# A change to a kernel

A Trainium2 kernel in raw Bass. Each change is traced through the code before it is run; then its result is given, and at the end why.

## The inputs

From the reference program:

~~~python
D_MODEL = 1024
BATCH = 1
SEQ = 512
DEPTH = 1
HEAD_DIM = 64
SWA_Q_HEADS = 8
SWA_KV_HEADS = 2
SWA_WINDOW = 128
FOX_HEADS = 8
BLOCK = 128
ROPE_THETA = 10000.0
N_EXPERTS = 32
TOP_K = 4
D_FF_EXPERT = D_MODEL
SWIGLU_LIMIT = 7.0
SWIGLU_ALPHA = 1.702
EPS = 1e-6
NEG = -1e30
ATTN_SCALE = HEAD_DIM ** -0.5
SWA_Q_W = SWA_Q_HEADS * HEAD_DIM
SWA_KV_W = SWA_KV_HEADS * HEAD_DIM
FOX_W = FOX_HEADS * HEAD_DIM
IN_SPLITS = (SWA_Q_W, SWA_KV_W, SWA_KV_W, FOX_W, FOX_W, FOX_W, FOX_HEADS, 2 * D_MODEL)
IN_W = SWA_Q_W + 2 * SWA_KV_W + 3 * FOX_W + FOX_HEADS + 2 * D_MODEL
kernel_name = "hybrid_swa_sink_fox_moe_block"
_drawn_inputs = setup_inputs
def setup_inputs(seed: int = 0) -> dict:
    key = jax.random.key(seed)
    ks = jax.random.split(key, 24)
    f32 = jnp.float32
    def nrm(k, shape, scale):
        return jax.random.normal(k, shape, f32) * scale
    L = DEPTH
    return {
        "x": nrm(ks[0], (BATCH, SEQ, D_MODEL), 1.0),
        "positions": (jnp.arange(SEQ, dtype=jnp.int32)[None, :]
                      + jax.random.randint(ks[1], (BATCH, 1), 0, 4096, dtype=jnp.int32)),
        "norm1_g": 1.0 + nrm(ks[2], (L, D_MODEL), 0.02),
        "w_in": nrm(ks[3], (L, D_MODEL, IN_W), D_MODEL ** -0.5),
        "b_forget": 3.0 + nrm(ks[4], (L, FOX_HEADS), 0.5),
        "b_gate": nrm(ks[5], (L, 2 * D_MODEL), 0.02),
        "q_norm_swa": 1.0 + nrm(ks[6], (L, HEAD_DIM), 0.02),
        "k_norm_swa": 1.0 + nrm(ks[7], (L, HEAD_DIM), 0.02),
        "sinks": nrm(ks[8], (L, SWA_Q_HEADS), 0.5),
        "q_norm_fox": 1.0 + nrm(ks[9], (L, HEAD_DIM), 0.02),
        "k_norm_fox": 1.0 + nrm(ks[10], (L, HEAD_DIM), 0.02),
        "w_o_swa": nrm(ks[11], (L, SWA_Q_W, D_MODEL), SWA_Q_W ** -0.5),
        "w_o_fox": nrm(ks[12], (L, FOX_W, D_MODEL), FOX_W ** -0.5),
        "w_out": nrm(ks[13], (L, D_MODEL, D_MODEL), D_MODEL ** -0.5),
        "norm2_g": 1.0 + nrm(ks[14], (L, D_MODEL), 0.02),
        "w_router": nrm(ks[15], (L, D_MODEL, N_EXPERTS), D_MODEL ** -0.5),
        "b_router": nrm(ks[16], (L, N_EXPERTS), 0.01),
        "w_gate_up": nrm(ks[17], (L, N_EXPERTS, D_MODEL, 2 * D_FF_EXPERT), D_MODEL ** -0.5),
        "b_gate_up": nrm(ks[18], (L, N_EXPERTS, 2 * D_FF_EXPERT), 0.01),
        "w_down": nrm(ks[19], (L, N_EXPERTS, D_FF_EXPERT, D_MODEL), D_FF_EXPERT ** -0.5),
        "b_down": nrm(ks[20], (L, N_EXPERTS, D_MODEL), 0.01),
    }
def setup_inputs(seed=0):
    import zlib
    import numpy as np
    out = dict(_drawn_inputs(seed))
    spreads = {}
    factors = {'b_gate': 4.408,
     'q_norm_swa': 3.457,
     'k_norm_swa': 3.969,
     'sinks': 31.057,
     'k_norm_fox': 3.563,
     'b_gate_up': 8.0,
     'b_down': 8.0}
    for name, (base, spread) in spreads.items():
        noise = np.random.default_rng([zlib.crc32(name.encode()), seed]).standard_normal(out[name].shape)
        drawn = base * np.exp(spread * noise) if base else spread * noise
        out[name] = __import__('jax').numpy.asarray(drawn.astype(out[name].dtype))
    for name, factor in factors.items():
        out[name] = (out[name] * factor).astype(out[name].dtype)
    return out
~~~

## The kernel

This version passes the check below. Parts that the changes do not touch are left out, as marked.

~~~python
from contextlib import ExitStack
import numpy as np
import concourse.bass as bass
from concourse import mybir
F32 = mybir.dt.float32
F32R = mybir.dt.float32r
BF16 = mybir.dt.bfloat16
I32 = mybir.dt.int32
ALU = mybir.AluOpType
ACT = mybir.ActivationFunctionType
AX = mybir.AxisListType
P = 128
HD = 64
ROPE_THETA = 10000.0
TOP_K = 4
LIMIT = 7.0
ALPHA = 1.702
EPS = 1e-6
NEG = -1e30
SCALE = HD ** -0.5
GW = 256
SLOTS = 96
MAGIC = 12582912.0
TWO_PI = 2.0 * np.pi
# ... lines 25 to 27 left out
def bc(ap, axis, n):
    new = ap.unsqueeze(axis)
    shape = list(new.shape)
    shape[axis] = n
    return new.broadcast_to(shape)
def hybrid_block(nc, x, positions, norm1_g, w_in, b_forget, b_gate, q_norm_swa, k_norm_swa, sinks,
                 q_norm_fox, k_norm_fox, w_o_swa, w_o_fox, w_out, norm2_g, w_router, b_router,
                 w_gate_up, b_gate_up, w_down, b_down, out):
    T, D = x.shape[1:]
    NB, KD = T // P, D // P
    HF = b_forget.shape[1]
    HQ = sinks.shape[1]
    QW, FW = HQ * HD, HF * HD
    KV = (w_in.shape[2] - QW - 3 * FW - HF - 2 * D) // (2 * HD)
    KVW = KV * HD
    QKV = QW + 2 * KVW + 3 * FW
    E, F = w_gate_up.shape[1], w_down.shape[2]
    F2 = 2 * F
    assert (NB, KD, HQ, HF, KV, E, F, QKV) == (4, 8, 8, 8, 2, 32, 1024, 2304)
    KA, VA, QF = QW, QW + KVW, QW + 2 * KVW
    KF, VF = QF + FW, QF + 2 * FW
    FL, GATE = QKV, QKV + HF
    SWA_H, FOX_H = HQ + KV, 2 * HF
    N_QKV, N_GATE, N_O, N_OUT = QKV // GW, 2 * D // GW, D // GW, D // GW
    G_GATE, G_O = N_QKV, N_QKV + N_GATE
    G_OUT = G_O + N_O
    G_END = G_OUT + N_OUT
    MAX_EXTRA = T * TOP_K // SLOTS
    LEVELS = -(-T // SLOTS) - 1
    ITEMS = E + MAX_EXTRA + 1
    N_AT, LAST_AT = 63, 62
# ... lines 59 to 63 left out
    with ExitStack() as ctx:
# ... lines 65 to 67 left out
            def __init__(self, size):
                self.start, self.end = Region.top, Region.top + size
                self.at = self.start
                Region.top = self.end
                assert self.end <= nc.sbuf_usable_end, (self.end, nc.sbuf_usable_end)
            def rewind(self, offset=0):
                self.at = self.start + offset
            def put(self, name, shape, dt=F32):
                size = int(np.prod(shape[1:])) * (2 if dt == BF16 else 4)
                t = nc.alloc_sbuf_tensor_at(name, shape, dt, offset=self.at)
                self.at += (size + 31) // 32 * 32
                assert self.at <= self.end, (name, self.at - self.end)
                return t
        K = 1024
# ... lines 82 to 94 left out
        o_tok = hold.put("o_tok", [P, NB, QW + FW])
# ... lines 96 to 111 left out
        x_tok = xreg.put("x_tok", [P, NB, D])
# ... lines 113 to 122 left out
        oT_h = r1.put("oT_h", [P, KD, T], F32R)
        oT_l = r1.put("oT_l", [P, KD, T], F32R)
# ... lines 125 to 142 left out
        zero_rows = r2.put("zero_rows", [SLOTS, D])
        r2.at -= D * 4
        gu_tok = r2.put("gu_tok", [SLOTS, 2, F // 2])
        c_hi = work.put("c_hi", [P, T], F32R)
# ... lines 147 to 171 left out
        HN = SWA_H + FOX_H
        ident = const.put("ident", [P, P])
# ... lines 174 to 187 left out
        c_rows = const.put("c_rows", [P, T], F32R)
# ... lines 189 to 235 left out
        ps = ctx.enter_context(nc.psum_tensor("ps", [P, 8, 512], F32))
# ... lines 237 to 239 left out
        h2_dram = nc.dram_tensor("h2_dram", (T, D), F32, kind="Internal").ap()
        acc_dram = nc.dram_tensor("acc_dram", (T + SLOTS, D), F32, kind="Internal").ap()
        BIG = 8.0 * T
# ... lines 243 to 249 left out
        def sem(name):
            return ctx.enter_context(nc.semaphore(name))
# ... lines 252 to 263 left out
        split_hi, split_lo = sem("split_hi"), sem("split_lo")
        group_done, group_out = sem("group_done"), sem("group_out")
# ... lines 266 to 268 left out
        lf_ready, c_ps, c_hi_ready, c_ready = sem("lf_ready"), sem("c_ps"), sem("c_hi_ready"), sem("c_ready")
# ... lines 270 to 274 left out
        snk_in, snk_exp, o_out = sem("snk_in"), sem("snk_exp"), sem("o_out")
        oT_ps, oT_hi, oT_ready = sem("oT_ps"), sem("oT_hi"), sem("oT_ready")
# ... lines 277 to 281 left out
        logits_ps, r_shifted, r_exp, picked = sem("logits_ps"), sem("r_shifted"), sem("r_exp"), sem("picked")
        place_ps, gates_ready, gateT_ps, gateT_ready = (sem("place_ps"), sem("gates_ready"), sem("gateT_ps"),
                                                        sem("gateT_ready"))
        bdn_ps, bdn_out, acc_set = sem("bdn_ps"), sem("bdn_out"), sem("acc_set")
        items_ready, zero_ready = sem("items_ready"), sem("zero_ready")
        sel_ready, list_ps, idx_ready, xg_in = sem("sel_ready"), sem("list_ps"), sem("idx_ready"), sem("xg_in")
        xT_ps, xT_ready = sem("xT_ps"), sem("xT_ready")
        gu_used = [sem(f"gu_used{k}") for k in range(KD)]
# ... lines 290 to 300 left out
        def gu_chunk(k):
            return gu_head[:, k, :] if k < 6 else gu_tail[:, k - 6, :]
        def split_columns(chunk):
            return chunk.rearrange("p (a b n) -> p a b n", a=2, b=2)[:, :, 1, :]
        def gu_low(k):
            return split_columns(gu_head_l[:, k, :] if k < 6 else gu_tail_l[:, k - 6, :])
        units = [(c, b, h) for c in range(NB) for b in (0, 1) for h in range(8)]
        NU = len(units)
        QKT = [(s, j) for s in range(4) for j in range((HQ // 2, KV, HF // 2, HF // 2)[s])]
        QKT_BANK = (4, 5, 2, 3)
        def width(n):
            c, fox, _ = units[n]
            return (c + 1) * P if fox else min(c + 1, 2) * P
# ... lines 314 to 347 left out
            def load_gu(e, k):
                src = w_gu_v[e, k] if isinstance(e, int) else w_gu_v[bass.ds(e, 1), k].rearrange("a p n -> (a p) n")
                sp.dma_start(gu_chunk(k), src).then_inc(gu_in[k], 16)
            def load_dn(e, j):
                src = w_dn_v[e, j] if isinstance(e, int) else w_dn_v[bass.ds(e, 1), j].rearrange("a p k n -> (a p) k n")
                sp.dma_start(wdn[:, j, :, :], src).then_inc(dn_in[j], 16)
# ... lines 354 to 393 left out
        def _(pool):
            steps = [0]
            def then(ins):
                steps[0] += 1
                ins.then_inc(pool_step, 1)
                pool.wait_ge(pool_step, steps[0])
# ... lines 400 to 431 left out
            g.tensor_scalar(spare[:, :], tok_f[:, 0:1], float(T), None, ALU.add).then_inc(consts, 1)
            pool.wait_ge(var_ready, 1)
            g.tensor_tensor(rstd[:, 0, :], ssq[:, 0, :], minus_half[:, 0, 0:NB], ALU.pow).then_inc(rstd_ready, 1)
            for c in range(NB):
                pool.wait_ge(hs_var, c + 1)
                g.tensor_tensor(hs_r[:, c, :], hs_sum[:, c, :], minus_half[:, c, :], ALU.pow).then_inc(hs_rstd, 1)
            pool.wait_ge(group_done, G_END)
            g.memset(zero_rows[:, :], 0.0).then_inc(zero_ready, 1)
            pool.wait_ge(var_ready, 2)
            g.tensor_tensor(rstd[:, 1, :], ssq[:, 1, :], minus_half[:, 0, 0:NB], ALU.pow).then_inc(rstd_ready, 1)
            def gather():
                g.indirect_dma_start(out=xg[:, :], out_offset=None, in_=h2_dram[:, :],
                                     in_offset=bass.IndirectOffsetOnAxis(ap=idx_g[:, :], axis=0)).then_inc(xg_in, 16)
            def add_rows(n, column):
                pool.wait_ge(consts, 1)
                pool.wait_ge(y_ready, n + 1)
                g.tensor_copy(idx_s[:, :], idx_all[:, column]).then_inc(idx_s_ready, 1)
                pool.wait_ge(acc_set, 32)
                pool.wait_ge(idx_s_ready, n)
                g.indirect_dma_start(out=acc_dram[:, :],
                                     out_offset=bass.IndirectOffsetOnAxis(ap=idx_s[:, :], axis=0),
                                     in_=ysb[:, :], in_offset=None, compute_op=ALU.add).then_inc(added, 16)
                pool.wait_ge(added, n * 16)
                pool.sem_inc(y_free, 1)
            pool.sem_inc(y_free, 1)
            pool.wait_ge(h2_stored, 16 * NB)
            pool.wait_ge(idx_ready, 1)
            gather()
            pool.wait_ge(idx_ready, 2)
            pool.wait_ge(xT_ps, 1)
            gather()
            pool.wait_ge(items_ready, 1)
            n_items = pool.value_load(items[0:1, N_AT:N_AT + 1], min_val=E, max_val=E + MAX_EXTRA)
            with pool.Fori(1, n_items) as i:
                pool.wait_ge(idx_ready, i + 2)
                pool.wait_ge(xT_ps, i + 1)
                pool.sem_inc(turn, 1)
                gather()
# ... lines 470 to 472 left out
        def _(act):
# ... lines 474 to 478 left out
            for c in range(NB):
                act.wait_ge(x_in[c], 16)
                sc.activation(hn_tok[:, c, :], x_tok[:, c, :], ACT.Square,
                              accum_out=ssq[:, 0, c:c + 1]).then_inc(squared, 1)
            def split_high(g):
                act.wait_ge(stage_in[g % 2], stage_waits[g])
                if g >= 2:
                    act.wait_ge(group_done, g - 1)
                sc.copy(st_h[:, g % 2], st_w[:, g % 2]).then_inc(split_hi, 1)
            split_high(0)
            act.wait_ge(wfl_in, 16)
            act.wait_ge(consts, 1)
            sc.copy(wfl_hl[:, :, 0:32], wfl[:, :, :]).then_inc(wfl_hi, 1)
            split_high(1)
            act.wait_ge(vcol_ready, 1)
            for k in range(KD):
                act.wait_ge(hT_ps, k + 1)
                sc.activation(hT_h[:, k, :], ps[:, k % 4, :], ACT.Identity,
                              scale=vcol[:, k:k + 1]).then_inc(hT_hi, 1)
            for g in range(G_GATE):
                if g >= 1:
                    split_high(g + 1)
                act.wait_ge(group_done, g + 1)
                sc.copy(tok[:, :, g * GW:(g + 1) * GW],
                        ps[:, g % 2 * 2:g % 2 * 2 + 2, :].rearrange("p b (c n) -> p (b c) n", c=2)).then_inc(group_out, 1)
            for g in range(G_GATE, G_O):
                c = g - G_GATE
                split_high(g + 1)
                if c < NB:
                    act.wait_ge(group_out, G_GATE)
                    if c >= 1:
                        act.wait_ge(sq_read, c)
                    sc.activation(sq[:, 0:SWA_H * HD], tok[:, c, 0:SWA_H * HD], ACT.Square)
                    sc.activation(sq[:, SWA_H * HD:], tok[:, c, QF:QF + FOX_H * HD], ACT.Square).then_inc(heads_sq, 1)
                if c == 0:
                    act.wait_ge(ang_ready, 1)
                    sc.activation(sin_t[:, :, :], ang[:, :, :], ACT.Sin)
                    sc.activation(cos_t[:, :, :], ang[:, :, :], ACT.Sin, scale=0.5).then_inc(sin_ready, 1)
                if c == 4:
                    act.wait_ge(fl_abs, 1)
                    sc.activation(fl_a[:, :, :], fl_a[:, :, :], ACT.Exp, scale=-1.0).then_inc(fl_exp, 1)
                    act.wait_ge(fl_exp, 1)
                    sc.activation(fl_a[:, :, :], fl_a[:, :, :], ACT.Ln, bias=1.0).then_inc(fl_ln, 1)
                act.wait_ge(group_done, g + 1)
                for d in (0, 1):
                    j = 2 * c + d
                    ins = sc.activation(gates_T[:, j, :], ps[:, g % 2 * 2 + d, :], ACT.Sigmoid,
                                        bias=vcol[:, 16 + j:17 + j])
                ins.then_inc(group_out, 1)
            split_high(G_O + 1)
            act.wait_ge(c_ps, 1)
            sc.activation(c_hi[:, :], ps[:, 7, :], ACT.Copy, scale=-1.0 / SCALE)
            for r in (0, 64):
                ins = sc.activation(c_rows[r:r + 32, :], ps[r:r + 32, 7, :], ACT.Copy, scale=-1.0 / SCALE)
            ins.then_inc(c_hi_ready, 1)
            for n in range(1, len(QKT), 2):
                s, j = QKT[n]
                act.wait_ge(qkT_ps, n + 1)
                dst, src = (qaT, kaT, qfT, kfT)[s][:, j, :], ps[:, QKT_BANK[n % 4], :]
                scale = 1.0 if s < 2 else g_fx[:, s - 2:s - 1]
                sc.activation(dst, src, ACT.Identity, scale=scale).then_inc(qkT_out[1], 1)
            for n in range(NU):
                act.wait_ge(shift, n + 1)
                if n >= 3:
                    act.wait_ge(pT_ps, n - 2)
                w = width(n)
                sc.activation(p_sb[:, n % 3, 0:w], ps[:, n % 4, 0:w], ACT.Exp, bias=nb[:, n:n + 1],
                              scale=SCALE, accum_out=den[:, n:n + 1]).then_inc(probs, 1)
                if n % 16 == 9:
                    act.wait_ge(snk_in, n // 16 + 1)
                    sc.activation(snk[:, :], snk[:, :], ACT.Exp).then_inc(snk_exp, 1)
            for k in range(KD):
                act.wait_ge(oT_ps, k + 1)
                sc.copy(oT_h[:, k, :], ps[:, k % 4, :]).then_inc(oT_hi, 1)
            for g in range(G_O, G_OUT):
                if g > G_O:
                    split_high(g + 1)
                for j in (2 * (g - G_O), 2 * (g - G_O) + 1):
                    act.wait_ge(m_sum, j + 1)
                    sc.copy(mT_h[:, j, :], merge_s[:, j % 2, :]).then_inc(m_hi, 1)
            def keep_odd(k):
                act.wait_ge(h2T_ps, k + 1)
                sc.activation(h2T[:, k, :], ps[:, 5, :], ACT.Identity,
                              scale=vcol[:, 8 + k:9 + k]).then_inc(h2T_out[1], 1)
            for m in range(N_OUT):
                if m + 1 < N_OUT:
# ... lines 565 to 579 left out
            act.wait_ge(gateT_ps, 1)
            sc.copy(gateT[:, :], ps[:, 5, 0:P]).then_inc(gateT_ready, 1)
            def sigmoid(i, first=False):
                act.wait_ge(g_ready, i + 1)
                if not first:
                    act.wait_ge(gs_ready, i)
                sc.activation(act_s[:, :, :], act_g[:, :, :], ACT.Sigmoid, scale=ALPHA).then_inc(sig_ready, 1)
            def down_high(n, js=range(4)):
                for j in js:
                    act.wait_ge(consts, 1)
                    act.wait_ge(dn_in[j], n * 16)
                    sc.copy(wdn_h[:, j], wdn[:, j]).then_inc(dn_hi, 1)
            def act_high(i):
                act.wait_ge(a_whole, i + 1)
                sc.copy(aT_h[:, :, :], aT[:, :, :]).then_inc(a_hi, 1)
            def gate_up_high(n, ks):
                for k in ks:
                    act.wait_ge(consts, 1)
                    act.wait_ge(gu_in[k], n * 16 + 16)
                    if k < 4:
                        act.wait_ge(gu_used[k + 4], n)
                    else:
                        act.wait_ge(gu_used[k - 4], n + 1)
                    sc.copy(gu_hi[:, k % 4], split_columns(gu_chunk(k))).then_inc(gu_hi_done, 1)
            def rows_high(n):
                act.wait_ge(xT_ready, n + 1)
                sc.copy(xT_h[:, :, :], xT[:, :, :]).then_inc(xT_hi, 1)
            def keep_rows(i):
                act.wait_ge(rows_done, i)
                for half in (0, 1):
                    sc.copy(gu_tok[:, half, :], ps[0:SLOTS, 1 + 2 * half, :]).then_inc(rows_kept, 1)
            def weigh(n, column):
                act.wait_ge(consts, 1)
                act.wait_ge(dn_used[3], n)
                act.wait_ge(y_free, n)
                sc.activation(ysb[:, :].rearrange("p (b n) -> p b n", b=2), ps[0:SLOTS, 4:6, :], ACT.Identity,
                              scale=gate_all[:, column]).then_inc(y_ready, 1)
            act.wait_ge(bdn_out, 8)
            act.dma_start(acc_dram[0:T, :].rearrange("(c p) d -> p c d", p=P), x_tok[:, :, :]).then_inc(acc_set, 16)
            act.wait_ge(zero_ready, 1)
            act.dma_start(acc_dram[T:T + SLOTS, :], zero_rows[:, :]).then_inc(acc_set, 16)
            act.sem_inc(gu_hi_done, KD)
            act.sem_inc(dn_hi, 4)
            rows_high(1)
            sigmoid(0, first=True)
            act.wait_ge(acc_set, 32)
            gate_up_high(1, range(4))
            act_high(0)
            act.wait_ge(items_ready, 1)
            def act_item(i, ahead=True):
                for j in range(4):
                    down_high(i, (j,))
                    gate_up_high(i, (4 + j,))
                keep_rows(i)
                if ahead:
                    rows_high(i + 1)
                    gate_up_high(i + 1, range(4))
                sigmoid(i)
                if ahead:
                    act_high(i)
                weigh(i, bass.ds(i - 1, 1))
# ... lines 641 to 647 left out
        def _(dve):
            v = nc.vector
            steps = [0]
            def then(ins):
                steps[0] += 1
                ins.then_inc(dve_step, 1)
                dve.wait_ge(dve_step, steps[0])
            def split_low(g):
                dve.wait_ge(split_hi, g + 1)
                v.tensor_tensor(st_l[:, g % 2], st_w[:, g % 2], st_h[:, g % 2].bitcast(F32),
                                ALU.subtract).then_inc(split_lo, 1)
# ... lines 659 to 701 left out
            heads_f = [tok[:, c, QF:QF + FOX_H * HD].rearrange("p (h d) -> p h d", d=HD) for c in range(NB)]
            for g in range(G_GATE, G_O):
                c = g - G_GATE
                split_low(g + 1)
                if c < NB:
                    dve.wait_ge(heads_sq, c + 1)
                    v.tensor_reduce(hs_sum[:, c, :], sq[:, :].rearrange("p (h d) -> p h d", d=HD),
# ... lines 709 to 743 left out
                        ins = v.scalar_tensor_tensor(out=lf[:, :, at:at + HF], in0=fl[:, :, :], scalar=0.0,
                                                     in1=fl_a[:, :, :], op0=ALU.min, op1=ALU.subtract)
                    ins.then_inc(lf_ready, 1)
            split_low(G_O + 1)
            dve.wait_ge(c_hi_ready, 1)
            for r in (32, 96):
                ins = v.scalar_tensor_tensor(out=c_rows[r:r + 32, :], in0=ps[r:r + 32, 7, :], scalar=-1.0 / SCALE,
                                             in1=c_hi[r:r + 32, :].bitcast(F32), op0=ALU.mult, op1=ALU.subtract)
            ins.then_inc(c_ready, 1)
            for n in range(0, len(QKT), 2):
                s, j = QKT[n]
                dve.wait_ge(qkT_ps, n + 1)
                dst, src = (qaT, kaT, qfT, kfT)[s][:, j, :], ps[:, QKT_BANK[n % 4], :]
                scale = 1.0 if s < 2 else g_fx[:, s - 2:s - 1]
                v.tensor_scalar(dst, src, scale, None, ALU.mult).then_inc(qkT_out[0], 1)
            def finish_block(u):
                c, b = u // 2, u % 2
                dve.wait_ge(probs, 8 * u + 8)
                sums = den[:, 8 * u:8 * u + 8]
                if b == 0:
                    dve.wait_ge(snk_exp, c + 1)
                    then(v.tensor_tensor(sums, sums, snk[:, :], ALU.add))
                then(v.reciprocal(rden[:, 8 * u:8 * u + 8], sums))
                dve.wait_ge(pv_done, 8 * u + 8)
                v.tensor_tensor(o_tok[:, c, b * QW:(b + 1) * QW].rearrange("p (h d) -> p h d", d=HD),
                                ps[:, 6 + b, :].rearrange("p (h d) -> p h d", d=HD),
                                bc(rden[:, 8 * u:8 * u + 8], 2, HD), ALU.mult).then_inc(o_out, 1)
            for n in range(NU + 5):
                if n < NU:
# ... lines 773 to 781 left out
                if n < NU:
# ... lines 783 to 786 left out
                    else:
                        v.tensor_scalar(nb[:, n:n + 1], mx[:, n:n + 1], -SCALE, None, ALU.mult).then_inc(shift, 1)
                    if b == 0 and h == 7:
                        dve.wait_ge(shift, n + 1)
                        v.tensor_tensor(snk[:, :], sink_bc[:, :], nb[:, n - 7:n + 1], ALU.add).then_inc(snk_in, 1)
                if n >= 12 and (n - 12) % 8 == 0:
                    finish_block((n - 12) // 8)
            for k in range(KD):
                dve.wait_ge(oT_hi, k + 1)
                v.tensor_tensor(oT_l[:, k, :], ps[:, k % 4, :], oT_h[:, k, :].bitcast(F32), ALU.subtract).then_inc(oT_ready, 1)
            def merge_low(j):
                dve.wait_ge(m_hi, j + 1)
                v.tensor_tensor(mT_l[:, j, :], merge_s[:, j % 2, :], mT_h[:, j, :].bitcast(F32),
                                ALU.subtract).then_inc(m_ready, 1)
            for g in range(G_O, G_OUT):
                if g > G_O:
                    split_low(g + 1)
                for d in (0, 1):
                    if d == 0:
                        dve.wait_ge(half_done, g - G_O + 1)
                    else:
                        dve.wait_ge(group_done, g + 1)
# ... lines 809 to 820 left out
            def keep_even(k):
                dve.wait_ge(h2T_ps, k + 1)
                v.tensor_scalar(h2T[:, k, :], ps[:, 4, :], vcol[:, 8 + k:9 + k], None, ALU.mult).then_inc(h2T_out[0], 1)
# ... lines 824 to 875 left out
            def pick(i, first=False):
                if not first:
                    dve.wait_ge(list_ps, i)
                for c in range(NB):
                    ins = v.tensor_scalar(sel[:, c, :], iota_f[:, 0:SLOTS],
                                          slot_tab[:, c, i:i + 1] if isinstance(i, int) else slot_tab[:, c, bass.ds(i, 1)],
                                          None, ALU.is_equal)
                ins.then_inc(sel_ready, 1)
            def index(i, first=False):
                col = slice(i, i + 1) if isinstance(i, int) else bass.ds(i, 1)
                dve.wait_ge(list_ps, i + 1)
                if not first:
                    dve.wait_ge(xg_in, i * 16)
                v.tensor_scalar(idx_g[:, :], list_v[:, 0:1], BIG, float(T - 1), ALU.add, ALU.min)
                v.tensor_scalar(idx_all[:, col], list_v[:, 0:1], BIG, spare[0:SLOTS, :], ALU.add, ALU.min)
                v.tensor_copy(gate_all[:, col], list_v[:, 1:2]).then_inc(idx_ready, 1)
            def move_rows(i, first=False):
                dve.wait_ge(xT_ps, i + 1)
                if not first:
                    dve.wait_ge(gu_used[KD - 1], i)
                v.tensor_tensor(xT[:, :, :], xT_ps_v, bc(vcol[:, 8:8 + KD], 2, SLOTS), ALU.mult).then_inc(xT_ready, 1)
            def rows_low(n):
                dve.wait_ge(xT_hi, n)
                v.tensor_tensor(xT_l[:, :, :], xT[:, :, :], xT_h[:, :, :].bitcast(F32), ALU.subtract).then_inc(xT_split, 1)
            def gate_up_low(n, ks):
                for k in ks:
                    dve.wait_ge(gu_hi_done, n * KD + (k + 1))
                    v.tensor_tensor(gu_low(k), split_columns(gu_chunk(k)), gu_hi[:, k % 4].bitcast(F32),
                                    ALU.subtract).then_inc(gu_split, 1)
            def activate(i, e, first=False, ahead=True):
                at = bgu[:, e, :] if isinstance(e, int) else bgu[:, bass.ds(e, 1), :].rearrange("p a j -> p (a j)")
                if not first:
                    dve.wait_ge(a_ready, i)
                if first:
                    dve.wait_ge(gu_used[KD - 1], 1)
                else:
                    dve.wait_ge(gu_turned, i)
                v.tensor_tensor(act_g[:, :, :], gu_v[:, 0:KD], bc(at[:, 0:KD], 2, SLOTS), ALU.add).then_inc(g_biased, 1)
                v.tensor_tensor(act_u[:, :, :], gu_v[:, KD:2 * KD], bc(at[:, KD:2 * KD], 2, SLOTS), ALU.add).then_inc(gu_out, 1)
                dve.wait_ge(g_biased, i + 1)
                v.tensor_scalar(act_g[:, :, :], act_g[:, :, :], LIMIT, None, ALU.min).then_inc(g_ready, 1)
                dve.wait_ge(gu_out, i + 1)
                v.tensor_scalar(act_u[:, :, :], act_u[:, :, :], LIMIT, -LIMIT, ALU.min, ALU.max).then_inc(u_ready, 1)
                if ahead:
                    rows_low(i + 1)
                    gate_up_low(i + 1, range(4))
                dve.wait_ge(sig_ready, i + 1)
                v.tensor_tensor(act_g[:, :, :], act_g[:, :, :], act_s[:, :, :], ALU.mult).then_inc(gs_ready, 1)
                dve.wait_ge(gs_ready, i + 1)
                dve.wait_ge(u_ready, i + 1)
                if not first:
                    dve.wait_ge(dn_used[3], i)
                v.scalar_tensor_tensor(out=aT[:, :, :], in0=act_u[:, :, :], scalar=1.0, in1=act_g[:, :, :],
                                       op0=ALU.add, op1=ALU.mult).then_inc(a_whole, 1)
                if ahead:
                    dve.wait_ge(a_hi, i + 1)
                    v.tensor_tensor(aT_l[:, :, :], aT[:, :, :], aT_h[:, :, :].bitcast(F32),
                                    ALU.subtract).then_inc(a_ready, 1)
            def down_low(n, js=range(4)):
                for j in js:
                    dve.wait_ge(dn_hi, n * 4 + (j + 1))
                    v.tensor_tensor(wdn_l[:, j], wdn[:, j], wdn_h[:, j].bitcast(F32),
                                    ALU.subtract).then_inc(dn_lo, 1)
            def add_bias(c):
                for m in (2 * c, 2 * c + 1):
                    n0 = m % 2 * 512
                    dve.wait_ge(bdn_ps, m + 1)
                    v.tensor_tensor(x_tok[:, c, n0:n0 + 512], x_tok[:, c, n0:n0 + 512], ps[:, 4 + m % 2, :],
                                    ALU.add).then_inc(bdn_out, 1)
# ... lines 945 to 979 left out
                    add_bias(c + 1)
            dve.sem_inc(gu_split, KD)
            dve.sem_inc(dn_lo, 4)
            move_rows(1)
            activate(0, 0, first=True)
            dve.wait_ge(bdn_out, 8)
            v.memset(need[:, 0:1], 0.0).then_inc(y_ready, 1)
            def dve_item(i, ahead=True):
                e = dve.value_load(items[0:1, bass.ds(i, 1)], min_val=0, max_val=E - 1)
                pick(i + 1)
                for j in range(4):
                    down_low(i, (j,))
                    gate_up_low(i, (4 + j,))
                    if j == 1:
                        index(i + 1)
                move_rows(i + 1)
                activate(i, e, ahead=ahead)
# ... lines 997 to 1001 left out
        def _(pe):
            pe.wait_ge(ident_done, 1)
            pe.wait_ge(rows_in, 64)
            pe.transpose(ps[:, 6, 0:32], vec_rows[:, :], ident[0:32, 0:32]).then_inc(rows_ps, 1)
            for j in range(2 * KD):
                ins = pe.transpose(ps[:, 7, j * E:(j + 1) * E], bgu_rows[:, j * P:(j + 1) * P], ident[0:E, 0:E])
# ... lines 1008 to 1016 left out
            def rows_times_group(dst, xh, xl, wh, wl, waits):
                n = xh.shape[1]
                for k in range(n):
                    if waits:
                        pe.wait_ge(m_ready, k + 1)
                    pe.matmul(dst, xh[:, k], wh[:, k], start=(k == 0), stop=False)
                    pe.matmul(dst, xh[:, k], wl[:, k], start=False, stop=False)
                    ins = pe.matmul(dst, xl[:, k], wh[:, k], start=False, stop=(k == n - 1))
                return ins
            def group_times_rows(dst, wh, wl, xh, xl):
                n = wh.shape[1]
                for k in range(n):
                    pe.matmul(dst, wh[:, k], xh[:, k], start=(k == 0), stop=False)
                    pe.matmul(dst, wh[:, k], xl[:, k], start=False, stop=False)
                    ins = pe.matmul(dst, wl[:, k], xh[:, k], start=False, stop=(k == n - 1))
                return ins
            def token_group(bank, buffer, xh, xl, waits=False):
                for c in range(NB):
                    dst = ps[:, bank + c // 2, c % 2 * GW:(c % 2 + 1) * GW]
                    s = slice(c * P, (c + 1) * P)
                    ins = rows_times_group(dst, xh[:, :, s], xl[:, :, s], st_h[:, buffer], st_l[:, buffer],
                                           waits and c == 0)
                ins.then_inc(group_done, 1)
# ... lines 1040 to 1043 left out
            with pe.Fori(0, G_GATE // 2 - 1) as pair:
                for b in (0, 1):
                    pe.wait_ge(split_lo, pair * 2 + (b + 3))
                    pe.wait_ge(group_out, pair * 2 + (b + 1))
                    token_group(2 * b, b, hT_h, hT_l)
            pe.wait_ge(wfl_ready, 1)
# ... lines 1050 to 1053 left out
            ins.then_inc(flT_ps, 1)
            pe.wait_ge(split_lo, G_GATE)
            pe.wait_ge(group_out, G_GATE - 2)
            token_group(0, 0, hT_h, hT_l)
            pe.wait_ge(flT_ready, 1)
# ... lines 1059 to 1061 left out
            ins.then_inc(fl_ps, 1)
            def gate_group(b):
                for d in (0, 1):
                    s = slice(d * P, (d + 1) * P)
                    ins = group_times_rows(ps[:, 2 * b + d, :], st_h[:, b, :, s], st_l[:, b, :, s], hT_h, hT_l)
                ins.then_inc(group_done, 1)
            with pe.Fori(0, N_GATE // 2) as pair:
                for b in (0, 1):
                    pe.wait_ge(split_lo, pair * 2 + (G_GATE + b + 1))
                    pe.wait_ge(group_out, pair * 2 + (G_GATE + b - 1))
                    gate_group((G_GATE + b) % 2)
            pe.wait_ge(lf_ready, 1)
            pe.wait_ge(bgu_ready, 1)
            for c in range(NB):
                ins = pe.matmul(ps[:, 7, c * P:T], lf[:, c, :], upto[:, 0:T - c * P], start=(c == 0), stop=(c == NB - 1))
            ins.then_inc(c_ps, 1)
            pe.wait_ge(qk_ready, NB)
            pe.wait_ge(group_out, G_O - 1)
            for n, (s, j) in enumerate(QKT):
                if n >= 4:
# ... lines 1082 to 1105 left out
            def unit_transposes(n):
                pe.wait_ge(probs, n + 1)
                if n >= 2:
                    pe.wait_ge(pT_ready, n - 1)
                for kb in range(width(n) // P):
                    ins = pe.transpose(ps[:, 4 + n % 2, kb * P:(kb + 1) * P], p_sb[:, n % 3, kb * P:(kb + 1) * P], ident[:, :])
                ins.then_inc(pT_ps, 1)
            def unit_values(n):
                c, fox, h = units[n]
                u, nk = n // 8, width(n) // P
                pe.wait_ge(pT_ready, n + 1)
                if n % 8 == 0 and u >= 2:
                    pe.wait_ge(o_out, u - 1)
                v0 = VF + h * HD if fox else VA + h // (HQ // KV) * HD
                for kb in range(nk):
                    ins = pe.matmul(ps[:, 6 + fox, h * HD:(h + 1) * HD], pT_sb[:, n % 2, kb * P:(kb + 1) * P],
                                    tok[:, c + 1 - nk + kb, v0:v0 + HD], start=(kb == 0), stop=(kb == nk - 1))
                ins.then_inc(pv_done, 1)
            pe.wait_ge(c_ready, 1)
            pe.wait_ge(group_out, G_O)
            pe.wait_ge(qkT_out[0], (len(QKT) + 1) // 2)
            pe.wait_ge(qkT_out[1], len(QKT) // 2)
# ... lines 1128 to 1131 left out
                    unit_transposes(n - 2)
                if n >= 3:
                    unit_values(n - 3)
            pe.wait_ge(o_out, 2 * NB)
            for k in range(KD):
                if k >= 4:
                    pe.wait_ge(oT_ready, k - 3)
                for c in range(NB):
                    ins = pe.transpose(ps[:, k % 4, c * P:(c + 1) * P], o_tok[:, c, k * P:(k + 1) * P], ident[:, :])
                ins.then_inc(oT_ps, 1)
            pe.wait_ge(oT_ready, KD)
            for g in range(G_O, G_OUT):
                pe.wait_ge(split_lo, g + 1)
                if g >= G_O + 2:
                    pe.wait_ge(m_sum, 2 * (g - G_O - 1))
                for d in (0, 1):
                    s = slice(d * P, (d + 1) * P)
                    for branch in (0, 1):
                        kk = slice(4 * branch, 4 * branch + 4)
                        ins = group_times_rows(ps[:, (g - G_O) % 2 * 4 + 2 * d + branch, :], st_h[:, g % 2, kk, s],
                                               st_l[:, g % 2, kk, s], oT_h[:, kk], oT_l[:, kk])
                    ins.then_inc(group_done if d else half_done, 1)
            def turn_x1(m):
                pe.wait_ge(x1_ready, m + 1)
                for k in (2 * m, 2 * m + 1):
                    if k >= 2:
                        pe.wait_ge(h2T_out[k % 2], k // 2)
                    for c in range(NB):
                        ins = pe.transpose(ps[:, 4 + k % 2, c * P:(c + 1) * P], x_tok[:, c, k * P:(k + 1) * P], ident[:, :])
                    ins.then_inc(h2T_ps, 1)
            def route(m):
                for k in (2 * m, 2 * m + 1):
                    pe.wait_ge(h2T_out[k % 2], k // 2 + 1)
                    for c in range(NB):
                        ins_logits[0] = pe.matmul(ps[:, 6, c * E:(c + 1) * E], h2T[:, k, c * P:(c + 1) * P], w_rt[:, k, :],
                                                  start=(k == 0 and c == 0), stop=(k == KD - 1), skip_group_check=True)
            ins_logits = [None]
            for g in range(G_OUT, G_END):
                pe.wait_ge(split_lo, g + 1)
                if g >= G_OUT + 2:
                    pe.wait_ge(x1_ready, g - G_OUT - 1)
# ... lines 1173 to 1191 left out
            def lists(i, first=False):
                pe.wait_ge(sel_ready, i + 1)
                if not first:
                    pe.wait_ge(idx_ready, i)
                for c in range(NB):
                    rhs = row_tab[:, c, i, :] if isinstance(i, int) else \
                        row_tab[:, c, bass.ds(i, 1), :].rearrange("p a t -> p (a t)")
                    ins = pe.matmul(list_v, sel[:, c, :], rhs, start=(c == 0), stop=(c == NB - 1))
                ins.then_inc(list_ps, 1)
            def turn_rows(i, first=False):
                pe.wait_ge(xg_in, i * 16 + 16)
                if not first:
                    pe.wait_ge(xT_ready, i)
                for k in range(KD):
                    ins = pe.transpose(xT_ps_v[:, k], xg[:, k * P:(k + 1) * P], ident[0:SLOTS, 0:SLOTS])
                ins.then_inc(xT_ps, 1)
            def bias_rows(c):
                pe.wait_ge(gateT_ready, 1)
                pe.wait_ge(b_dn_in, 16 * NB)
                for m in (2 * c, 2 * c + 1):
                    if m >= 2:
                        pe.wait_ge(bdn_out, m - 1)
                    pe.matmul(ps[:, 4 + m % 2, :], gateT[c * E:(c + 1) * E, :],
                              b_dn[c * E:(c + 1) * E, m % 2 * 512:(m % 2 + 1) * 512], start=True, stop=True).then_inc(bdn_ps, 1)
# ... lines 1216 to 1241 left out
            def turn_gate_up(i):
                for half in (0, 1):
                    pe.wait_ge(rows_kept, i * 2)
                    for j in range(4):
                        ins = pe.transpose(gu_v[:, 8 * half + 4 + j], gu_tok[:, half, j * P:(j + 1) * P],
                                           ident[0:SLOTS, 0:SLOTS])
                ins.then_inc(gu_turned, 1)
            def last_down(n):
                pe.wait_ge(a_whole, n)
                pe.wait_ge(y_ready, n)
                for f in range(KD):
                    pe.wait_ge(last_dn_in[f // 2], 16)
                    for half in (0, 1):
                        w = gu_head[:, f // 2, f % 2 * D + half * 512:f % 2 * D + (half + 1) * 512]
                        ins = pe.matmul(ps[0:SLOTS, 4 + half, :], aT[:, f, :], w, start=(f == 0), stop=(f == KD - 1))
                ins.then_inc(dn_used[3], 1)
# ... lines 1258 to 1285 left out
_INS = ["x", "positions", "norm1_g", "w_in", "b_forget", "b_gate", "q_norm_swa", "k_norm_swa", "sinks",
        "q_norm_fox", "k_norm_fox", "w_o_swa", "w_o_fox", "w_out", "norm2_g", "w_router", "b_router",
        "w_gate_up", "b_gate_up", "w_down", "b_down"]
def kernel(**inputs):
# ... lines 1290 to 1294 left out
    for name in _INS:
        a = _np.ascontiguousarray(inputs[name])
        arrays[f"in_{name}_dram"] = a
        args.append(nc.dram_tensor(f"in_{name}_dram", a.shape, mybir.dt.from_np(a.dtype), kind="ExternalInput").ap())
    args.append(nc.dram_tensor("out_0_dram", inputs["x"].shape, F32, kind="ExternalOutput").ap())
# ... lines 1300 to 1303 left out
~~~

## The check

Each version is built for the chip and then run in the instruction-level simulator with its race detector on. The run must end, and the outputs must be finite and agree with the reference within bounds. A version can fail by a data race, a semaphore race, a deadlock, NaN or inf, wrong values, a read of memory that it has not written, or a refusal by the build. The simulator fills memory that was never written with NaN and refuses most reads of bytes that still belong to an earlier tile.

## Change 1, to the kernel above

~~~diff
--- before.py
+++ after.py
@@ -282,7 +282,8 @@
         logits_ps, r_shifted, r_exp, picked = sem("logits_ps"), sem("r_shifted"), sem("r_exp"), sem("picked")
         place_ps, gates_ready, gateT_ps, gateT_ready = (sem("place_ps"), sem("gates_ready"), sem("gateT_ps"),
                                                         sem("gateT_ready"))
-        bdn_ps, bdn_out, acc_set = sem("bdn_ps"), sem("bdn_out"), sem("acc_set")
+        bdn_ps, bdn_out, spare_set = sem("bdn_ps"), sem("bdn_out"), sem("spare_set")
+        acc_set = [sem(f"acc_set{c}") for c in range(NB)]
         items_ready, zero_ready = sem("items_ready"), sem("zero_ready")
         sel_ready, list_ps, idx_ready, xg_in = sem("sel_ready"), sem("list_ps"), sem("idx_ready"), sem("xg_in")
         xT_ps, xT_ready = sem("xT_ps"), sem("xT_ready")
@@ -446,7 +447,7 @@
                 pool.wait_ge(consts, 1)
                 pool.wait_ge(y_ready, n + 1)
                 g.tensor_copy(idx_s[:, :], idx_all[:, column]).then_inc(idx_s_ready, 1)
-                pool.wait_ge(acc_set, 32)
+                pool.wait_ge(spare_set, 16)
                 pool.wait_ge(idx_s_ready, n)
                 g.indirect_dma_start(out=acc_dram[:, :],
                                      out_offset=bass.IndirectOffsetOnAxis(ap=idx_s[:, :], axis=0),
@@ -460,6 +461,9 @@
             pool.wait_ge(idx_ready, 2)
             pool.wait_ge(xT_ps, 1)
             gather()
+            pool.wait_ge(spare_set, 16)
+            for c in range(NB):
+                pool.wait_ge(acc_set[c], 16)
             pool.wait_ge(items_ready, 1)
             n_items = pool.value_load(items[0:1, N_AT:N_AT + 1], min_val=E, max_val=E + MAX_EXTRA)
             with pool.Fori(1, n_items) as i:
@@ -489,12 +493,12 @@
             act.wait_ge(wfl_in, 16)
             act.wait_ge(consts, 1)
             sc.copy(wfl_hl[:, :, 0:32], wfl[:, :, :]).then_inc(wfl_hi, 1)
-            split_high(1)
             act.wait_ge(vcol_ready, 1)
             for k in range(KD):
                 act.wait_ge(hT_ps, k + 1)
                 sc.activation(hT_h[:, k, :], ps[:, k % 4, :], ACT.Identity,
                               scale=vcol[:, k:k + 1]).then_inc(hT_hi, 1)
+            split_high(1)
             for g in range(G_GATE):
                 if g >= 1:
                     split_high(g + 1)
@@ -503,7 +507,14 @@
                         ps[:, g % 2 * 2:g % 2 * 2 + 2, :].rearrange("p b (c n) -> p (b c) n", c=2)).then_inc(group_out, 1)
             for g in range(G_GATE, G_O):
                 c = g - G_GATE
-                split_high(g + 1)
+                if g + 1 < G_O:
+                    split_high(g + 1)
+                else:
+                    act.wait_ge(c_ps, 1)
+                    sc.activation(c_hi[:, :], ps[:, 7, :], ACT.Copy, scale=-1.0 / SCALE)
+                    for r in (0, 64):
+                        ins = sc.activation(c_rows[r:r + 32, :], ps[r:r + 32, 7, :], ACT.Copy, scale=-1.0 / SCALE)
+                    ins.then_inc(c_hi_ready, 1)
                 if c < NB:
                     act.wait_ge(group_out, G_GATE)
                     if c >= 1:
@@ -525,18 +536,14 @@
                     ins = sc.activation(gates_T[:, j, :], ps[:, g % 2 * 2 + d, :], ACT.Sigmoid,
                                         bias=vcol[:, 16 + j:17 + j])
                 ins.then_inc(group_out, 1)
-            split_high(G_O + 1)
-            act.wait_ge(c_ps, 1)
-            sc.activation(c_hi[:, :], ps[:, 7, :], ACT.Copy, scale=-1.0 / SCALE)
-            for r in (0, 64):
-                ins = sc.activation(c_rows[r:r + 32, :], ps[r:r + 32, 7, :], ACT.Copy, scale=-1.0 / SCALE)
-            ins.then_inc(c_hi_ready, 1)
             for n in range(1, len(QKT), 2):
                 s, j = QKT[n]
                 act.wait_ge(qkT_ps, n + 1)
                 dst, src = (qaT, kaT, qfT, kfT)[s][:, j, :], ps[:, QKT_BANK[n % 4], :]
                 scale = 1.0 if s < 2 else g_fx[:, s - 2:s - 1]
                 sc.activation(dst, src, ACT.Identity, scale=scale).then_inc(qkT_out[1], 1)
+            split_high(G_O)
+            split_high(G_O + 1)
             for n in range(NU):
                 act.wait_ge(shift, n + 1)
                 if n >= 3:
@@ -549,7 +556,7 @@
                     sc.activation(snk[:, :], snk[:, :], ACT.Exp).then_inc(snk_exp, 1)
             for k in range(KD):
                 act.wait_ge(oT_ps, k + 1)
-                sc.copy(oT_h[:, k, :], ps[:, k % 4, :]).then_inc(oT_hi, 1)
+                sc.copy(oT_h[:, k, :], ps[:, k, :]).then_inc(oT_hi, 1)
             for g in range(G_O, G_OUT):
                 if g > G_O:
                     split_high(g + 1)
@@ -596,10 +603,10 @@
                 for k in ks:
                     act.wait_ge(consts, 1)
                     act.wait_ge(gu_in[k], n * 16 + 16)
-                    if k < 4:
+                    if k >= 4:
+                        act.wait_ge(gu_used[k - 4], n + 1)
+                    elif not (isinstance(n, int) and n == 1):
                         act.wait_ge(gu_used[k + 4], n)
-                    else:
-                        act.wait_ge(gu_used[k - 4], n + 1)
                     sc.copy(gu_hi[:, k % 4], split_columns(gu_chunk(k))).then_inc(gu_hi_done, 1)
             def rows_high(n):
                 act.wait_ge(xT_ready, n + 1)
@@ -614,17 +621,20 @@
                 act.wait_ge(y_free, n)
                 sc.activation(ysb[:, :].rearrange("p (b n) -> p b n", b=2), ps[0:SLOTS, 4:6, :], ACT.Identity,
                               scale=gate_all[:, column]).then_inc(y_ready, 1)
-            act.wait_ge(bdn_out, 8)
-            act.dma_start(acc_dram[0:T, :].rearrange("(c p) d -> p c d", p=P), x_tok[:, :, :]).then_inc(acc_set, 16)
             act.wait_ge(zero_ready, 1)
-            act.dma_start(acc_dram[T:T + SLOTS, :], zero_rows[:, :]).then_inc(acc_set, 16)
+            act.dma_start(acc_dram[T:T + SLOTS, :], zero_rows[:, :]).then_inc(spare_set, 16)
+            for c in range(NB):
+                act.wait_ge(bdn_out, 2 * c + 2)
+                act.dma_start(acc_dram[c * P:(c + 1) * P, :], x_tok[:, c, :]).then_inc(acc_set[c], 16)
             act.sem_inc(gu_hi_done, KD)
             act.sem_inc(dn_hi, 4)
+            for k in range(4):
+                act.wait_ge(acc_set[k], 16)
+                gate_up_high(1, (k,))
             rows_high(1)
             sigmoid(0, first=True)
-            act.wait_ge(acc_set, 32)
-            gate_up_high(1, range(4))
             act_high(0)
+            act.wait_ge(spare_set, 16)
             act.wait_ge(items_ready, 1)
             def act_item(i, ahead=True):
                 for j in range(4):
@@ -702,7 +712,8 @@
             heads_f = [tok[:, c, QF:QF + FOX_H * HD].rearrange("p (h d) -> p h d", d=HD) for c in range(NB)]
             for g in range(G_GATE, G_O):
                 c = g - G_GATE
-                split_low(g + 1)
+                if g + 1 < G_O:
+                    split_low(g + 1)
                 if c < NB:
                     dve.wait_ge(heads_sq, c + 1)
                     v.tensor_reduce(hs_sum[:, c, :], sq[:, :].rearrange("p (h d) -> p h d", d=HD),
@@ -744,7 +755,6 @@
                         ins = v.scalar_tensor_tensor(out=lf[:, :, at:at + HF], in0=fl[:, :, :], scalar=0.0,
                                                      in1=fl_a[:, :, :], op0=ALU.min, op1=ALU.subtract)
                     ins.then_inc(lf_ready, 1)
-            split_low(G_O + 1)
             dve.wait_ge(c_hi_ready, 1)
             for r in (32, 96):
                 ins = v.scalar_tensor_tensor(out=c_rows[r:r + 32, :], in0=ps[r:r + 32, 7, :], scalar=-1.0 / SCALE,
@@ -756,6 +766,8 @@
                 dst, src = (qaT, kaT, qfT, kfT)[s][:, j, :], ps[:, QKT_BANK[n % 4], :]
                 scale = 1.0 if s < 2 else g_fx[:, s - 2:s - 1]
                 v.tensor_scalar(dst, src, scale, None, ALU.mult).then_inc(qkT_out[0], 1)
+            split_low(G_O)
+            split_low(G_O + 1)
             def finish_block(u):
                 c, b = u // 2, u % 2
                 dve.wait_ge(probs, 8 * u + 8)
@@ -793,7 +805,7 @@
                     finish_block((n - 12) // 8)
             for k in range(KD):
                 dve.wait_ge(oT_hi, k + 1)
-                v.tensor_tensor(oT_l[:, k, :], ps[:, k % 4, :], oT_h[:, k, :].bitcast(F32), ALU.subtract).then_inc(oT_ready, 1)
+                v.tensor_tensor(oT_l[:, k, :], ps[:, k, :], oT_h[:, k, :].bitcast(F32), ALU.subtract).then_inc(oT_ready, 1)
             def merge_low(j):
                 dve.wait_ge(m_hi, j + 1)
                 v.tensor_tensor(mT_l[:, j, :], merge_s[:, j % 2, :], mT_h[:, j, :].bitcast(F32),
@@ -918,6 +930,7 @@
                 v.tensor_scalar(act_u[:, :, :], act_u[:, :, :], LIMIT, -LIMIT, ALU.min, ALU.max).then_inc(u_ready, 1)
                 if ahead:
                     rows_low(i + 1)
+                if ahead and not first:
                     gate_up_low(i + 1, range(4))
                 dve.wait_ge(sig_ready, i + 1)
                 v.tensor_tensor(act_g[:, :, :], act_g[:, :, :], act_s[:, :, :], ALU.mult).then_inc(gs_ready, 1)
@@ -980,6 +993,7 @@
                     add_bias(c + 1)
             dve.sem_inc(gu_split, KD)
             dve.sem_inc(dn_lo, 4)
+            gate_up_low(1, range(4))
             move_rows(1)
             activate(0, 0, first=True)
             dve.wait_ge(bdn_out, 8)
@@ -1065,16 +1079,22 @@
                     s = slice(d * P, (d + 1) * P)
                     ins = group_times_rows(ps[:, 2 * b + d, :], st_h[:, b, :, s], st_l[:, b, :, s], hT_h, hT_l)
                 ins.then_inc(group_done, 1)
-            with pe.Fori(0, N_GATE // 2) as pair:
+            with pe.Fori(0, N_GATE // 2 - 1) as pair:
                 for b in (0, 1):
                     pe.wait_ge(split_lo, pair * 2 + (G_GATE + b + 1))
                     pe.wait_ge(group_out, pair * 2 + (G_GATE + b - 1))
                     gate_group((G_GATE + b) % 2)
+            pe.wait_ge(split_lo, G_O - 1)
+            pe.wait_ge(group_out, G_O - 3)
+            gate_group((G_O - 2) % 2)
             pe.wait_ge(lf_ready, 1)
             pe.wait_ge(bgu_ready, 1)
             for c in range(NB):
                 ins = pe.matmul(ps[:, 7, c * P:T], lf[:, c, :], upto[:, 0:T - c * P], start=(c == 0), stop=(c == NB - 1))
             ins.then_inc(c_ps, 1)
+            pe.wait_ge(split_lo, G_O)
+            pe.wait_ge(group_out, G_O - 2)
+            gate_group((G_O - 1) % 2)
             pe.wait_ge(qk_ready, NB)
             pe.wait_ge(group_out, G_O - 1)
             for n, (s, j) in enumerate(QKT):
@@ -1132,14 +1152,12 @@
                     unit_transposes(n - 2)
                 if n >= 3:
                     unit_values(n - 3)
-            pe.wait_ge(o_out, 2 * NB)
             for k in range(KD):
-                if k >= 4:
-                    pe.wait_ge(oT_ready, k - 3)
+                if k % 4 == 0:
+                    pe.wait_ge(o_out, 2 * NB - 1 + k // 4)
                 for c in range(NB):
-                    ins = pe.transpose(ps[:, k % 4, c * P:(c + 1) * P], o_tok[:, c, k * P:(k + 1) * P], ident[:, :])
+                    ins = pe.transpose(ps[:, k, c * P:(c + 1) * P], o_tok[:, c, k * P:(k + 1) * P], ident[:, :])
                 ins.then_inc(oT_ps, 1)
-            pe.wait_ge(oT_ready, KD)
             for g in range(G_O, G_OUT):
                 pe.wait_ge(split_lo, g + 1)
                 if g >= G_O + 2:
@@ -1148,6 +1166,8 @@
                     s = slice(d * P, (d + 1) * P)
                     for branch in (0, 1):
                         kk = slice(4 * branch, 4 * branch + 4)
+                        if g == G_O and d == 0:
+                            pe.wait_ge(oT_ready, 4 * branch + 4)
                         ins = group_times_rows(ps[:, (g - G_O) % 2 * 4 + 2 * d + branch, :], st_h[:, g % 2, kk, s],
                                                st_l[:, g % 2, kk, s], oT_h[:, kk], oT_l[:, kk])
                     ins.then_inc(group_done if d else half_done, 1)
~~~

### Trace

1. The hunks, in the diff's order.
 - Semaphores: `acc_set` becomes a list of four, and `spare_set` is new.
 - Pool: `add_rows` waits `spare_set`. Five waits come before the `Fori`.
 - ACT: `split_high(1)` moves behind the hT loop. The c_hi/c_rows copies move into trip g=16. Splits 17 and 18 move behind the QKT copies. oT copies read bank k.
 - ACT experts: `gate_up_high` skips one wait at n==1. The acc stores are cut per block. `gate_up_high(1)` moves ahead of `rows_high(1)`.
 - DVE: splits 17 and 18 move; oT_l reads bank k; `gate_up_low(1)` moves ahead of `move_rows(1)`.
 - PE: gate groups 15 and 16 are unrolled around the c_ps matmuls. oT transposes use banks 0 to 7. `oT_ready` waits sit inside group 17.

2. Constants: G_GATE = 2304/256 = 9, G_O = 17, G_OUT = 21, G_END = 25. QKT has 4+2+4+4 = 14 entries.

3. PE gate groups. The `Fori` has pairs 0, 1, 2, hence groups 9 to 14. The first trip waits `split_lo` 10 and `group_out` 8. The last trip, pair 2 with b=1, waits 15 and 13. Then group 15 waits `split_lo` 16 and `group_out` 14, and group 16 waits 17 and 15. These are the values the old pair 3 gave. Parities give banks 2,3 for group 15 and 0,1 for group 16, and `(G_O - 2) % 2` = 1 agrees.

4. Do c_ps and trip g=16 wait on each other? ACT at g=15 runs `split_high(16)`, waits `group_done` 16 (PE group 15) and raises `group_out` to 16. At g=16 it waits `c_ps`. PE has group 15 behind it and waits `lf_ready`. DVE's lf needs `fl_ln`, issued by ACT at c==4, g=13. DVE at g=16 now skips its split, so it does not wait on ACT there. PE raises `c_ps`, then runs group 16 on `split_lo` 17, whose ACT half was issued at g=15. There is no cycle in the printed lines. The trip at which DVE computes lf lies in left-out lines, but no printed wait ties it to group 16.

5. Bank 7 while group 16 runs: ACT reads bank 7, PE writes banks 0,1, and DVE reads bank 7 after `c_hi_ready`, which is on ACT's last copy. The next writer of bank 7 is `unit_values`, after `c_ready`. QKT banks are 4,5,2,3. Banks 2,3 are free by `group_out` 16. That use is separated.

 c_hi is written slightly earlier relative to DVE: `split_lo` 16 and `lf_ready` now precede it, where `split_lo` 17 did. Work-region neighbours are left out, so no overlap can be shown.

6. Splits 17 and 18. In-loop splits reach `split_high(16)` at g=15, then 17 and 18 follow the QKT copies, and 19 starts at g=18 in the merge loop, so none is missed or doubled. DVE's counts match: `split_low(17)` waits `split_hi` 18. `split_high(17)` waits `group_done` 16, so group 15's reads of st_h[1] are over; 18 waits 17, so group 16 is over. Both engines finish their own QKT copies before these waits, so PE's QKT loop is fed. The SP stage-load lines are left out.

7. `split_high(1)` after the hT loop. Could DVE stand at `split_low(1)` before it drains an hT bank? PE reuses banks k%4, so hT needs DVE's drain; if DVE ran `split_low(1)` first it would wait for `split_hi` 2 while ACT waited for `hT_ps` 5. DVE's order there is in left-out lines 659 to 701. No printed line shows the cycle, so this stays a residual risk.

8. oT transposes. For k=0..3 PE waits `o_out` 7, i.e. blocks u=0..6. Columns k*128 below 512 are the `b == 0` half, and u=6 is c=3, b=0, so all four blocks of that half are written. For k=4..7, `o_out` 8 adds u=7. Sources are complete.

 Are the target banks free? Banks 0 to 3 were last read by ACT's Exp; `unit_transposes(63)` waited `probs` 64, and DVE's shift precedes that. Banks 4,5 were drained by `pT_ready` 64, awaited in `unit_values(63)`. Bank 6 is read by u=6 and bank 7 by u=7, both covered by `o_out` 8. During k<4 DVE may still read bank 7; PE writes 0 to 3. The Trainium skill's PSUM page keeps different banks apart.

 oT_h may alias older r1 data. ACT writes it after `oT_ps`, and the TensorE page says matmuls start and complete in program order, so all PE unit reads are done. DVE's `finish_block(7)` falls at n=68, the last loop trip, and reads o_tok, rden and bank 7 only.

9. Group 17 writes banks 0,1 for d=0 and 2,3 for d=1. Before branch 0 it waits `oT_ready` 4: DVE has read banks 0 to 3 after `oT_hi`, so ACT's reads are over too, and oT 0..3 are ready. Branch 1 waits 8 for oT 4..7. Group 18 writes banks 4 to 7, after that 8. The removed `oT_ready` waits are replaced in full.

10. acc stores. Block c is stored after `bdn_out` 2c+2, the two `add_bias` halves of that block. The Pool waits all four plus `spare_set` before the `Fori`, where scatters are printed to begin, so accumulate DMAs cannot meet the stores. Each DMA semaphore has one DMA and is awaited at 16, so no partial completion can satisfy another's wait.

11. zero_rows shares bytes with gu_tok. `keep_rows` writes gu_tok in items, after ACT's `wait_ge(spare_set, 16)`. Closed.

12. `gate_up_high(1, (k,))` waits `acc_set[k]`. `gu_hi[:, k]` holds 2×512 fp32 = 4 KiB, as does `x_tok[:, k, :]`; the wait per k fits an overlay slot for slot. gu_hi's placement is left out. At n=1 the wait `gu_used[k+4]` 1 is skipped. Item 0's split is replaced by `sem_inc(gu_hi_done, KD)`, so no printed read of gu_hi precedes. Later n in `act_item` are register expressions and keep the wait.

13. DVE runs `gate_up_low(1)` earlier. It waits `gu_hi_done` 9..12, which come after ACT's +8 in ACT order; `gu_split` then passes 8 only after DVE's own +8. Does the load `gu_in[k]` 32 need DVE to go on? Item 0's PE gate_up finishes before `move_rows(1)` in any case, since that waits `gu_used[7]` 1, and `a_whole` of item 0 previously followed these same splits, so the loads never needed the down product. `rows_high(1)` waits `xT_ready` 2, from `move_rows(1)`, which ACT's split no longer sits behind. No cycle. `activate(first)` skips its own low split, so the count stays 4. `gu_low(k)` writes after the chunk is reloaded and copied; where gu_head_l lies, and part of gate_up, are left out.

14. Weighing. No printed line fails. The riskiest new access is the transposes into banks 4 to 7 while u=7 is draining, closed by `pe.wait_ge(o_out, 2 * NB - 1 + k // 4)`. What remains is unseen: DVE's place for `split_low(1)`, a possible deadlock, and overlays of gu_hi and c_hi, a possible race. The forecast is a pass.

Verdict before the run: it passes the check (chance of passing: 77 in 100).

### Result

The version passed the check.

## Why change 1 passed

A near version failed with a data race:

~~~text
PsumBankConflict: PSUM bank conflict (core 0): PE WRITE(ps) and the earlier Activation READ(ps) both use PSUM bank 0, partitions 0-31, and nothing orders them: the earlier instruction is Activation instruction #156 and engine PE is only synchronized with Activation instructions through #155.
Prior Instruction I-1010 : ACT TensorCopy wait:S[oT_ps]>=5 out=[dt.float32r@oT_h_77_set+2048:[[4096, 128], [1, 512]]] in=[dt.float32@ps_set:[[4096, 128], [1, 512]]]  update:S[oT_hi]++1
[cut]
~~~

From that version to this one:

~~~diff
--- before.py
+++ after.py
@@ -557,5 +557,5 @@
             for k in range(KD):
                 act.wait_ge(oT_ps, k + 1)
-                sc.copy(oT_h[:, k, :], ps[:, k % 4, :]).then_inc(oT_hi, 1)
+                sc.copy(oT_h[:, k, :], ps[:, k, :]).then_inc(oT_hi, 1)
             for g in range(G_O, G_OUT):
                 if g > G_O:
@@ -806,5 +806,5 @@
             for k in range(KD):
                 dve.wait_ge(oT_hi, k + 1)
-                v.tensor_tensor(oT_l[:, k, :], ps[:, k % 4, :], oT_h[:, k, :].bitcast(F32), ALU.subtract).then_inc(oT_ready, 1)
+                v.tensor_tensor(oT_l[:, k, :], ps[:, k, :], oT_h[:, k, :].bitcast(F32), ALU.subtract).then_inc(oT_ready, 1)
             def merge_low(j):
                 dve.wait_ge(m_hi, j + 1)
@@ -1156,8 +1156,6 @@
                 if k % 4 == 0:
                     pe.wait_ge(o_out, 2 * NB - 1 + k // 4)
-                if k >= 4:
-                    pe.wait_ge(oT_ready, k - 3)
                 for c in range(NB):
-                    ins = pe.transpose(ps[:, k % 4, c * P:(c + 1) * P], o_tok[:, c, k * P:(k + 1) * P], ident[:, :])
+                    ins = pe.transpose(ps[:, k, c * P:(c + 1) * P], o_tok[:, c, k * P:(k + 1) * P], ident[:, :])
                 ins.then_inc(oT_ps, 1)
             for g in range(G_O, G_OUT):
~~~

The easiest place to break was PSUM under the oT transposes. Group 17 now starts in bank 0 after `pe.wait_ge(oT_ready, 4 * branch + 4)` with branch 0, so only four oT blocks are known to be drained; bank 1 belongs to branch 1, which waits 8. That count is enough because the transposes write `ps[:, k, c * P:(c + 1) * P]`: blocks 0 to 3 own banks 0 to 3, and blocks 4 to 7 own banks 4 to 7. `oT_ready` 4 follows `oT_hi` 4, so both ACT and DVE have finished with banks 0 to 3.

The near version kept `ps[:, k % 4, ...]`. Block 4 then went back to bank 0. The message shows an ACT copy with `wait:S[oT_ps]>=5` into `oT_h_77_set+2048`, which is 4*512, so k=4, reading bank 0. PE's conflicting write is ordered only through ACT instruction #155, one short of that copy. The message as printed does not name the write, but after block 4's transposes the next PE write to bank 0 in the code is the first matmul of group 17, and `oT_ready` 4 covers only blocks 0 to 3.

Banks 4 to 7 are free for the second half by `pe.wait_ge(o_out, 2 * NB - 1 + k // 4)` and the `pT_ready` 64 wait. The rule, two engines on one bank and quadrant need an order, comes from the message and the PSUM page.

On a chip. No chip run of this version is shown, and a pass in the simulator leaves that open.

The trace in hindsight. The forecast was right. Steps 8 and 9 decided it: a bank per oT block, with `oT_ready` 4 covering banks 0 to 3 before group 17.

Step 4 holds on the printed lines: DVE's wait for `c_hi_ready` comes after the loop, behind lf, so it closes no cycle.

Step 8 is false in "reads o_tok, rden and bank 7 only": `finish_block(7)` writes o_tok, and its reciprocal reads `den` and writes `rden`. The placement of `den` is left out, so that the block touches nothing under oT_h was not shown by the printed lines; the pass settles it for the simulator.

Step 10 is false in "where scatters are printed to begin": no printed line calls `add_rows`. Its calls are in left-out lines, so their place behind the five waits was assumed.

The pass settles, for the simulator, the doubts left open in step 7 (DVE's place for `split_low(1)`), step 5 (neighbours of c_hi) and step 12 (placement of gu_hi). Those rested on left-out lines, as did part of step 13. Step 14 named the transposes into banks 4 to 7 as the riskiest access, closed by the `o_out` wait; the near run points instead at the bank index together with the `oT_ready` 4 wait.

To carry over. When a full wait on a ring of PSUM banks is cut to a partial count, list which bank each later block uses and check that the partial count covers every reader of the banks written next.
